# A change to a kernel

A Trainium2 kernel in raw Bass. Each change is traced through the code before it is run; then its result is given, and at the end why.

## The inputs

From the reference program:

~~~python
D_MODEL = 2048
BATCH = 1
SEQ = 256
DEPTH = 1
CHUNK = 64
EPS = 1e-6
RET_HEADS = 8
RET_QK_DIM = D_MODEL // 16
RET_V_DIM = D_MODEL // 8
RET_QK_WIDTH = RET_HEADS * RET_QK_DIM
RET_V_WIDTH = RET_HEADS * RET_V_DIM
ROPE_BASE = 10000.0
ATT_HEAD_DIM = 64
ATT_Q_HEADS = D_MODEL // ATT_HEAD_DIM
ATT_KV_HEADS = ATT_Q_HEADS // 8
ATT_Q_WIDTH = ATT_Q_HEADS * ATT_HEAD_DIM
ATT_KV_WIDTH = ATT_KV_HEADS * ATT_HEAD_DIM
ATT_WINDOW = 128
WIN_CHUNKS = ATT_WINDOW // CHUNK
SPLITS = (RET_QK_WIDTH, RET_QK_WIDTH, RET_V_WIDTH, RET_V_WIDTH, ATT_Q_WIDTH, ATT_KV_WIDTH, ATT_KV_WIDTH)
IN_WIDTH = sum(SPLITS)
N_BRANCHES = 2
D_FF = 4 * D_MODEL
kernel_name = "hybrid_retention_swa_sink_gated_block"
_drawn_inputs = setup_inputs
def setup_inputs(seed: int = 0) -> dict:
    key = jax.random.key(seed)
    ks = jax.random.split(key, 14)
    f32 = jnp.float32
    def w(k, shape, fan_in):
        return jax.random.normal(k, shape, f32) * (fan_in ** -0.5)
    def gain(k, shape):
        return 1.0 + 0.02 * jax.random.normal(k, shape, f32)
    return {
        "x": jax.random.normal(ks[0], (BATCH, SEQ, D_MODEL), f32),
        "norm_mix_g": gain(ks[1], (DEPTH, D_MODEL)),
        "w_in": w(ks[2], (DEPTH, D_MODEL, IN_WIDTH), D_MODEL),
        "ret_norm_g": gain(ks[3], (DEPTH, RET_V_WIDTH)),
        "attn_sinks": 0.5 * jax.random.normal(ks[4], (DEPTH, ATT_Q_HEADS), f32),
        "w_ret_branch": w(ks[5], (DEPTH, RET_V_WIDTH, D_MODEL), RET_V_WIDTH),
        "w_attn_branch": w(ks[6], (DEPTH, ATT_Q_WIDTH, D_MODEL), ATT_Q_WIDTH),
        "w_gate": w(ks[7], (DEPTH, D_MODEL, N_BRANCHES * D_MODEL), D_MODEL),
        "w_out": w(ks[8], (DEPTH, D_MODEL, D_MODEL), D_MODEL),
        "norm_ffn_g": gain(ks[9], (DEPTH, D_MODEL)),
        "w_up": w(ks[10], (DEPTH, D_MODEL, D_FF), D_MODEL),
        "w_down": w(ks[11], (DEPTH, D_FF, D_MODEL), D_FF),
        "norm_final_g": gain(ks[12], (D_MODEL,)),
    }
def setup_inputs(seed=0):
    import zlib
    import numpy as np
    out = dict(_drawn_inputs(seed))
    spreads = {}
    factors = {'norm_mix_g': 3.837,
     'ret_norm_g': 22.49,
     'attn_sinks': 195.07,
     'norm_ffn_g': 11.478,
     'norm_final_g': 24.535}
    for name, (base, spread) in spreads.items():
        noise = np.random.default_rng([zlib.crc32(name.encode()), seed]).standard_normal(out[name].shape)
        drawn = base * np.exp(spread * noise) if base else spread * noise
        out[name] = __import__('jax').numpy.asarray(drawn.astype(out[name].dtype))
    for name, factor in factors.items():
        out[name] = (out[name] * factor).astype(out[name].dtype)
    return out
~~~

## The kernel

This version passes the check below. Parts that the changes do not touch are left out, as marked.

~~~python
import concourse.bass as bass
from concourse import mybir
from contextlib import ExitStack
import numpy as np
P = 128
D = 2048
S = 256
TILES = S // P
COLS = 512
KCH = D // P
UNITS = 8
UCH = KCH // UNITS
SQ = 32
LOADS = 4
GROUPS = D // COLS
GCH = COLS // P
EPS = 1e-6
CHUNK = 64
NCHUNK = S // CHUNK
PAIRS = NCHUNK // 2
# ... lines 21 to 33 left out
KEYS = [(0, CHUNK, 0), (0, 2 * CHUNK, 0), (CHUNK, 2 * CHUNK, 1), (2 * CHUNK, 2 * CHUNK, 2)]
class Block:
    def __init__(self, first, step=0, j=0, shift=0, ends=UNITS - 1):
        self.shift, self.ends = shift, ends
        self.number = j * step + first
        self.parity = first % 2
        self.turn = j * (step // 2) + first // 2
        self.reused = first >= 2
        self.very_first = first == 0
        self.ffn = first >= FFN
        self.second = first == 1 and not later(j)
    def unit(self, u):
        return self.number * UNITS + (self.shift + u + 1)
    def done(self):
        return self.unit(self.ends)
    def raw_at(self, u):
        k = (self.shift + u) * UCH % KCH
        return slice(k, k + UCH)
    def ring_at(self, u):
        k = (self.shift + u) * UCH % (KCH // 2)
        return slice(k, k + UCH)
    def slot(self, u):
        return (self.shift + u) // 2 % LOADS
    def filled(self, u):
        return (self.number + (self.shift + u) // UNITS) * 16 + 16
    def part(self, u):
        return self.number * UNITS + (self.shift + u - 1)
    def low(self, u):
        return self.part(u)
def later(n):
    return not (type(n) is int and n == 0)
class Steps:
    def __init__(self, sem):
        self.sem, self.base, self.here, self.total = sem, 0, 0, 0
# ... lines 68 to 74 left out
        self.before, self.base, self.here = self.total, j * per + (self.total - first * per), 0
# ... lines 76 to 79 left out
LAST = 68
FFN = 37
B6 = 37
# ... lines 83 to 92 stand in the diff
        (self.j, self.k, c), self.standing = pair, standing
        self.c = c
        self.upper, self.lower = slice(c * GCH, c * GCH + UCH), slice(c * GCH + UCH, c * GCH + GCH)
    def sums(self, m):
        return self.n * (SUMS + 1) + m
    def halves(self, m):
        return self.n * SUMS + m
    def products(self, m):
        return self.n * PRODUCTS + m
    def folds(self, m):
        return self.folds_before + m
# ... lines 104 to 109 stand in the diff
            hosted = i in LATE and not first
            E = Block(B6 + i, 8, q, before)
# ... lines 112 to 126 stand in the diff
            self.down_end = [Block(D0, 8, q, 6), Block(D1, 8, q)]
        else:
            self.down = [Block(D0, 8, q, 0, self.units[0] - 1), Block(D1, 8, q, -left_out[0], self.units[1] - 1)]
# ... lines 130 to 142 stand in the diff
def build(nc, x, x_t, w_in, w_ret, w_att, w_gate, w_out, w_up, w_down, g_fin,
          small_c, decay_c, out):
    f32, f32r = mybir.dt.float32, mybir.dt.float32r
# ... lines 146 to 148 left out
    with ctx:
        here = [(nc.sbuf_base + 63) // 64 * 64]
        def place(name, shape, dt, at=None):
            size = int(np.prod(shape[1:])) * 4
            if at is None:
                at = here[0]
                here[0] += (size + 31) // 32 * 32
            return nc.alloc_sbuf_tensor_at(name, shape, dt, offset=at)
        def sem(name):
            return ctx.enter_context(nc.semaphore(name))
        K = 1024
# ... lines 160 to 163 left out
        tb_hi = place("tb_hi", [P, KCH, S], f32r)
        tb_lo = place("tb_lo", [P, KCH, S], f32r)
# ... lines 166 to 169 left out
        mix = place("mix", [P, TILES, D], f32)
# ... lines 171 to 174 left out
        buf = [place(f"buf{i}", [P, TILES, COLS], f32) for i in range(4)]
# ... lines 176 to 201 left out
        sums = place("sums", [P, PAIRS, 8], f32)
# ... lines 203 to 226 left out
        acc = [ctx.enter_context(nc.psum_tensor(f"acc{i}", [P, TILES, COLS], f32)) for i in range(2)]
# ... lines 228 to 237 left out
        evacuated = [sem("evacuated0"), sem("evacuated1")]
        xt_full = [sem(f"xt_full{u}") for u in range(UNITS)]
# ... lines 240 to 247 left out
        xres_full = [sem(f"xres_full{j}") for j in range(GROUPS)]
# ... lines 249 to 251 left out
        t_full, t_free = sem("t_full"), sem("t_free")
# ... lines 253 to 268 left out
        x1_sq, ms2_ready, rstd2_ready = sem("x1_sq"), sem("ms2_ready"), sem("rstd2_ready")
        down_sq, ms3_ready, rstd3_ready = sem("down_sq"), sem("ms3_ready"), sem("rstd3_ready")
        tile_done, added, last_sq = sem("tile_done"), sem("added"), sem("last_sq")
# ... lines 272 to 278 stand in the diff
        T_STAGE4 = T_STAGE3 + 4
        T_STAGE5 = T_STAGE4 + 4
        T_STAGE6 = T_STAGE5 + 4
        B1, B2, B3, B4, B5 = 1, 9, 17, 25, 33
        spare = [a[:].rearrange("p (k n) s -> p k (n s)", n=COLS // S) for a in (ta_hi, ta_lo)]
        def last_slot(part, u):
            ring = (whi, wlo)[part]
# ... lines 286 to 292 stand in the diff
        by_tile = exchanged_at.rearrange("p i (m t) n -> p m t i n", t=TILES)
        tokens = [slice(t * P, (t + 1) * P) for t in range(TILES)]
        def mixed_halves(c):
            return mixed_his[c - (GROUPS - 2)], mixed_los[c - (GROUPS - 2)]
        mixed = buf[2][:].rearrange("p t (c n) -> p (t c n)", n=P).rearrange("p (m k n) -> p m k n", m=MIXED, n=P)
# ... lines 298 to 304 stand in the diff
        gmix_at = slice(SMALL - 4 * KCH, SMALL - 3 * KCH)
        def halves_in_turn(cols):
# ... lines 307 to 319 left out
        def _(sp):
            def load(B, src, s):
                src = src.rearrange("(k p) n -> p k n", p=P)
                sp.lower_ap_dma(src)
                if B.second and s == 0:
                    sp.wait_ge(half_lo, UCH)
                elif not B.very_first:
                    sp.wait_ge(lo_ready, B.number * UNITS + (B.shift + 2 * s - UNITS))
                at = B.slot(2 * s)
                sp.dma_start(raw[:, GCH * at:GCH * (at + 1), :],
                             src).then_inc(raw_full[at], 16)
# ... lines 331 to 333 left out
            def load_xt(u):
                ch = slice(u * UCH, (u + 1) * UCH)
                sp.dma_start(xt[:, ch, :], x_t[:, ch, :]).then_inc(xt_full[u], 16)
            w = w_in[0:D, OFF_AKV:OFF_AKV + COLS].rearrange("(k p) n -> p k n", p=P)
            load_xt(0)
            sp.dma_start(raw[:, 1:UCH, :], w[:, 1:UCH, :]).then_inc(second_full, 16)
            load_xt(1)
            sp.dma_start(raw[:, UCH:2 * UCH, :], w[:, UCH:2 * UCH, :]).then_inc(raw_full[0], 16)
# ... lines 342 to 367 left out
            sp.wait_ge(av_full, KV_HEADS * PAIRS)
            sp.wait_ge(qk_turned, KV_HEADS)
            sp.dma_start(decay[:], decay_c).then_inc(decay_full, 16)
            stage3(0)
            with sp.Fori(1, 4) as j:
                stage3(j)
            stage4(0)
            with sp.Fori(1, 4) as j:
                stage4(j)
            for j in range(GROUPS):
                if j == GROUPS - 1:
                    load_block(Block(B5), w_out, 0)
                sp.wait_ge(m_ready, j + 1)
                sp.dma_start(mix[:, :, j * COLS:(j + 1) * COLS],
                             x[:, j * COLS:(j + 1) * COLS].rearrange("(t p) n -> p t n", p=P)).then_inc(xres_full[j], 16)
            for j in range(1, GROUPS):
                load_block(Block(B5 + j), w_out, j * COLS)
# ... lines 385 to 396 stand in the diff
                E, u = G.entries, G.at + 2
                parts = [w_down[ds(row + k * P, UCH * P), ds(G.k * COLS, COLS)].rearrange("(k p) n -> p k n", p=P)
                         for k in (G.lower.start, G.upper.start)]
                for src in parts:
                    sp.lower_ap_dma(src)
                sp.wait_ge(lo_ready, E.number * UNITS + (E.shift + u - UNITS))
                sp.dma_start(raw[:, E.raw_at(u), :], parts[0]).then_inc(raw_full[E.slot(u)], 16)
                sp.dma_start(raw[:, E.raw_at(u + 1), :], parts[1]).then_inc(corner_full, 16)
# ... lines 405 to 445 stand in the diff
                stage6(q, False)
            stage6(3, False, True)
            for t in range(TILES):
                for h in range(2):
                    cols = slice(ACT_COLS + h * DVE_COLS, ACT_COLS + (h + 1) * DVE_COLS)
                    sp.wait_ge(final_dve, 2 * t + h + 1)
                    sp.dma_start(out[t * P:(t + 1) * P, cols], final[:, t, cols]).then_inc(stored, 16)
            sp.wait_ge(stored, 3 * TILES * 16)
        @block.tensor
        def _(pe):
            def gemm(B, hi, lo, u0, u1, among=None):
                for u in range(u0, u1):
                    if u == 0 and B.reused:
                        pe.wait_ge(evacuated[B.parity], B.turn)
                    halves = B.very_first and u == 1
                    if B.very_first and u in (2, 3):
                        pe.wait_ge(half_lo, u + 1)
                    elif not halves:
                        pe.wait_ge(lo_ready, B.low(u))
                    for kk in range(UCH):
                        if halves:
                            pe.wait_ge(half_lo, kk + 1)
                        elif B.very_first and u in (2, 3) and kk == 1:
                            pe.wait_ge(lo_ready, B.low(u))
                        k, slot = u * UCH + kk, B.ring_at(u).start + kk
                        low = wlo[:, slot, :]
                        for t in range(TILES):
                            tok = slice(t * P, (t + 1) * P)
                            for n, (a, b) in enumerate(((hi, whi[:, slot, :]), (hi, low), (lo, whi[:, slot, :]))):
                                last = nc.tensor.matmul(paired(acc[B.parity][:, t, :]), a[:, k, tok], halves_in_turn(b),
                                                        start=(k == 0 and n == 0), stop=(k == (B.ends + 1) * UCH - 1 and n == 2))
                        if among and kk == 0:
                            among()
                    last.then_inc(unit_done, 1)
            def scores(g, pair):
# ... lines 481 to 486 left out
                for e in range(2):
                    c = 2 * pair + e
                    k0, kn, _ = KEYS[c]
# ... lines 490 to 622 left out
            for j in range(GROUPS):
                if j == 0:
                    pe.wait_ge(t_free, T_STAGE4 + 3)
# ... lines 626 to 629 left out
                if j == 0:
                    pe.wait_ge(t_free, T_STAGE4 + 4)
                gemm(Block(B5 + j), tc_hi, tc_lo, 7, 8)
            def stage6(q, first, last=False):
                Q = Quarter(q, first, last)
                for i in range(GROUPS):
                    (E, tail), G = Q.up[i], Q.late[i]
                    if first and i == 0:
# ... lines 638 to 642 left out
                        gemm(E, ta_hi, ta_lo, 7, 8)
                    else:
                        gemm(E, ta_hi, ta_lo, 0, 6)
                        if G:
                            seven_products(G)
                        gemm(tail, ta_hi, ta_lo, 6, 8)
                pe.wait_ge(t_free, q * 4 + (T_STAGE6 + 2))
                gemm(Q.down[0], tb_hi, tb_lo, 0, 4)
                if last:
                    pe.wait_ge(t_free, q * 4 + (T_STAGE6 + 3))
                    gemm(Q.down[0], tb_hi, tb_lo, 4, 6)
                    gemm(Q.down[1], tb_hi, tb_lo, 0, 6)
                    pe.wait_ge(t_free, q * 4 + (T_STAGE6 + 4))
# ... lines 656 to 670 stand in the diff
                    for n, (a, b) in enumerate(((a_hi, w_hi), (a_hi, w_lo), (a_lo, w_hi))):
                        done = nc.tensor.matmul(paired(bank), a[:, kk, :], halves_in_turn(b[:, kk, :]),
                                                start=(start and kk == 0 and n == 0), stop=(stop and kk == UCH - 1 and n == 2),
                                                skip_group_check=alone)
                return done
            def seven_products(G, J=None, K=None):
                E, u = G.entries, G.at
                upper, lower = G.upper, G.lower
                mixed_hi, mixed_lo = mixed_halves(G.c)
                def units(k, t):
                    return tb_hi[:, k, tokens[t]], tb_lo[:, k, tokens[t]]
# ... lines 682 to 684 left out
                T1, T2, T3 = [(sum_hi[:, m], sum_lo[:, m]) for m in range(SUMS)]
                pe.wait_ge(lo_ready, E.low(u))
                product(chain, units(upper, 0), weights(u), start=True, stop=True).then_inc(unit_done, 1)
                pe.wait_ge(lo_ready, E.low(u + 1))
                if G.standing:
                    product(acc[J.parity][:, 0, :], units(lower, 0), weights(u + 1), stop=True, alone=False).then_inc(unit_done, 1)
                else:
                    product(second, units(lower, 0), weights(u + 1), start=True, stop=True).then_inc(unit_done, 1)
                pe.wait_ge(mixed_lo_ready, G.mixed)
                pe.wait_ge(sum_lo_ready, G.halves(2))
                pe.wait_ge(folded, G.folds(1))
                product(chain, S2, T2, stop=True).then_inc(product_done, 1)
                if G.standing:
                    pe.wait_ge(evacuated[K.parity], K.turn)
                right = acc[K.parity][:, 0, :] if G.standing else third
                product(right, S1, T1, start=True, stop=True).then_inc(product_done, 1)
                pe.wait_ge(sum_lo_ready, G.halves(3))
                pe.wait_ge(folded, G.folds(2))
                product(chain, S3, T3, stop=True).then_inc(product_done, 1)
                pe.wait_ge(lo_ready, E.low(u + 2))
                pe.wait_ge(folded, G.folds(3))
                product(right, S4, weights(u + 2), stop=not G.standing).then_inc(unit_done, 1)
# ... lines 707 to 712 left out
            def rest_of_unit(B, u, w, tiles):
                for kk in range(UCH):
                    k = u * UCH + kk
                    for t in tiles:
                        for n, (a, b) in enumerate(((tb_hi, w[0]), (tb_hi, w[1]), (tb_lo, w[0]))):
                            done = nc.tensor.matmul(paired(acc[B.parity][:, t, :]), a[:, k, tokens[t]], halves_in_turn(b[:, kk, :]),
# ... lines 719 to 721 left out
            def rest(B):
                for u in range(B.ends + 1):
                    pe.wait_ge(lo_ready, B.low(u))
                    at = B.ring_at(u)
                    rest_of_unit(B, u, (whi[:, at, :], wlo[:, at, :]), range(TILES)).then_inc(unit_done, 1)
            def rest_by_tile(B):
                for t in range(TILES):
                    for u in range(B.ends + 1):
                        if t == 0:
                            pe.wait_ge(lo_ready, B.low(u))
                        done = rest_of_unit(B, u, [last_slot(part, u + 2) for part in range(2)], (t,))
# ... lines 733 to 738 left out
        def _(act):
            def split(B, u0, u1):
                for u in range(u0, u1):
                    if B.very_first and u % 2 == 0:
                        act.wait_ge(even_full[u // 2 - 1], 16)
                    elif u % 2 == 0 or B.very_first:
                        act.wait_ge(raw_full[B.slot(u)], B.filled(u))
                    if not B.very_first or u >= 4:
                        act.wait_ge(unit_done, B.unit(u - 4))
                    nc.scalar.activation(whi[:, B.ring_at(u), :], raw[:, B.raw_at(u), :],
                                         ACT.Copy).then_inc(hi_ready, 1)
# ... lines 750 to 764 left out
            def exps(g, pair):
                n = g * PAIRS + pair
                act.wait_ge(negm_ready, n + 1)
                for e in range(2):
                    kn = KEYS[2 * pair + e][1]
                    for b in range(4):
                        at = slice(4 * e + b, 4 * e + b + 1)
# ... lines 772 to 924 left out
            def stage4(j, first):
# ... lines 926 to 932 left out
                if first:
                    hi_from_gained(T_STAGE3 + 3, buf[2], tb_hi, 3)
# ... lines 935 to 937 left out
                else:
                    act.wait_ge(evacuated[0], R.turn)
                scaled(G, buf[2], ACT.Tanh, rstd_half).then_inc(evacuated[1], 1)
                split(R, 4, 8)
# ... lines 942 to 951 stand in the diff
                B = Block(B5 + j)
                split(B, 0, 4)
                split(B, 4, 5)
                if j:
                    if j == 1:
                        act.wait_ge(t_full, T_STAGE4 + 4)
                    residual_squares(Block(B5 + j - 1), j - 1, x1_sq)
# ... lines 959 to 961 left out
                else:
                    hi_from_gained(T_STAGE5 + j - 1, buf[2], ta_hi, j - 1)
# ... lines 964 to 1016 stand in the diff
            def split_for_seven(G, B, begin, squares_of=None):
# ... lines 1018 to 1024 stand in the diff
                split(B, u - 1, u + 3)
                act.wait_ge(sum_set, G.sums(SUMS + 1))
                split(B, u + 3, u + 4)
            def sums_hi(G, m, n):
                act.wait_ge(sum_set, G.sums(n))
                nc.scalar.activation(sum_hi[:, m], weight_sums(G)[m], ACT.Copy).then_inc(sum_hi_ready, 1)
            def split_last(B, u0, u1):
# ... lines 1032 to 1037 left out
            def squared_relu(B):
                scaled(B, buf[0], ACT.Relu, rstd2).then_inc(evacuated[B.parity], 1)
                act.wait_ge(evacuated[B.parity], B.turn + 1)
                nc.scalar.activation(buf[0][:], buf[0][:], ACT.Square).then_inc(u_ready, 1)
# ... lines 1042 to 1057 left out
        def _(dve):
            V_ = nc.vector
            mine = Steps(own)
            def split(B, u0, u1):
                for u in range(u0, u1):
                    dve.wait_ge(hi_ready, B.part(u))
                    at = B.ring_at(u)
                    V_.tensor_tensor(wlo[:, at, :], raw[:, B.raw_at(u), :],
                                     whi[:, at, :].bitcast(f32), ALU.subtract).then_inc(lo_ready, 1)
            pieces = [(i, o) for i in range(0, P, SQ) for o in range(0, P, SQ)]
            def turn(src, dst, n0, n1, done=None):
                for i, o in pieces[n0:n1]:
                    last = V_.transpose(dst(i, o), src[i:i + SQ, :, :, o:o + SQ])
                if done:
                    last.then_inc(done, 1)
            def by_chunk(src):
                return src.rearrange("p t (m f) -> p m t f", f=P)
# ... lines 1075 to 1077 left out
            def to_queries(i, o):
                at = i % CHUNK
                return qT[o:o + SQ].rearrange("p (t c) m n -> p m t c n", t=TILES)[:, :, :, i // CHUNK, at:at + SQ]
            def split_and_turn(B, u0, u1, before, src, ready, n):
                dve.wait_ge(ready, n)
                dve.wait_ge(t_free, before)
                for u in range(u0, u1):
                    at = [16 * (u - u0 + i) // (u1 - u0) for i in range(2)]
# ... lines 1086 to 1098 left out
            def lo_by_halves(n, src, hi, lo, g, done):
                for h in range(2):
                    at = ds(g * GCH + h * UCH, UCH)
# ... lines 1102 to 1383 left out
            def add_residual(B, j):
                dve.wait_ge(unit_done, B.done())
                sl = mix[:, :, j * COLS:(j + 1) * COLS]
                V_.tensor_tensor(by_half_tiles(sl), by_half_tiles(sl), unpaired_tiles(acc[B.parity][:]),
                                 ALU.add).then_inc(evacuated[B.parity], 1)
            def inverse_rms(done):
                mine.step(V_.tensor_reduce(sum2[:], ssq2[:], AX.X, ALU.add))
                mine.wait(dve)
                V_.tensor_scalar(msq[:, 0:2], sum2[:], 1.0 / D, EPS, ALU.mult, ALU.add).then_inc(done, 1)
            for j in range(GROUPS + 1):
# ... lines 1394 to 1412 left out
                if j == GROUPS:
                    dve.wait_ge(x1_sq, 4)
                    inverse_rms(ms2_ready)
            def stage6(q, first, last=False):
                Q = Quarter(q, first, last)
                for i in range(1 if first else 0, GROUPS):
                    (E, tail), G = Q.up[i], Q.late[i]
                    if i == 0:
                        split(E, 0, 3)
                        add_residual(Q.last_down, 3)
# ... lines 1423 to 1478 stand in the diff
                dve.wait_ge(mixed_hi_ready, before + 1)
                V_.tensor_tensor(lo[:], mixed, hi[:].bitcast(f32), ALU.subtract).then_inc(mixed_lo_ready, 1)
            def lo_from_exchanged(n, g):
                for h in range(2):
                    dve.wait_ge(t_hi, n * 2 + (h - 1))
                    hi, lo = [a[:, g * GCH + h * UCH:g * GCH + (h + 1) * UCH, :].rearrange("p m (t i n) -> p (m t) i n", t=TILES, n=SQ)
# ... lines 1485 to 1491 stand in the diff
                dve.wait_ge(raw_full[E.slot(u)], E.filled(u))
                dve.wait_ge(corner_full, G.n * 16 + 16)
                V_.tensor_tensor(T1, left_up, right_up, ALU.add).then_inc(sum_set, 1)
                dve.wait_ge(raw_full[E.slot(u + 2)], E.filled(u + 2))
                dve.wait_ge(mixed_lo_ready, G.mixed)
# ... lines 1497 to 1508 stand in the diff
                E, u = G.entries, G.at
                split(E, u + 2, u + 3)
                dve.wait_ge(unit_done, E.unit(u))
                fold(0, G.j, chain, ALU.add)
                split(E, u + 3, u + 4)
                dve.wait_ge(product_done, G.products(1))
                fold(0, G.k, chain, ALU.subtract)
                dve.wait_ge(product_done, G.products(2))
                fold(1, G.k, acc[K.parity][:, 0, :], ALU.add)
                part(K, 0, 1)
                dve.wait_ge(product_done, G.products(3))
                dve.wait_ge(folded, G.folds(3))
                fold(1, G.k, chain, ALU.subtract)
                fold(1, G.j, chain, ALU.add)
                part(K, 1, 2)
                dve.wait_ge(folded, G.folds(5))
                add_residual(E, G.j)
                part(K, 2, K.ends + 1)
            def fold_in_passing(G, B):
# ... lines 1528 to 1530 left out
                fold(0, G.j, chain, ALU.add)
# ... lines 1532 to 1535 left out
                fold(1, G.k, third, ALU.add)
                dve.wait_ge(product_done, G.products(3))
                dve.wait_ge(folded, G.folds(3))
                fold(1, G.k, chain, ALU.subtract)
                split(B, 6, 7)
                fold(0, G.j, second, ALU.add)
                dve.wait_ge(unit_done, E.unit(u + 2))
                fold(0, G.k, third, ALU.add)
# ... lines 1544 to 1550 stand in the diff
                V_.tensor_tensor(m[1], a11, a21, ALU.subtract).then_inc(mixed_set, 1)
                dve.wait_ge(mixed_set, before * MIXED + 1)
                V_.tensor_tensor(m[2], m[0], a11, ALU.subtract).then_inc(mixed_set, 1)
                dve.wait_ge(mixed_set, before * MIXED + 3)
                V_.tensor_tensor(m[3], m[2], a12, ALU.add).then_inc(mixed_set, 1)
            def sums_lo(G, m):
                dve.wait_ge(sum_hi_ready, G.halves(m + 1))
                V_.tensor_tensor(sum_lo[:, m], weight_sums(G)[m], sum_hi[:, m].bitcast(f32), ALU.subtract).then_inc(sum_lo_ready, 1)
            def fold(t, j, bank, how):
                sl = by_half(mix[:, t, j * COLS:(j + 1) * COLS])
                V_.tensor_tensor(sl, sl, unpaired(bank), how).then_inc(folded, 1)
            def split_last(B, u0, u1):
# ... lines 1563 to 1571 left out
            for B in (Block(LAST - 3), Block(LAST - 2), Block(LAST - 1)):
                dve.wait_ge(evacuated[B.parity], B.turn + 1)
# ... lines 1574 to 1576 left out
            dve.wait_ge(down_sq, 3)
            for t in range(TILES):
                sl = mix[:, t, early:D]
                dve.wait_ge(tile_done, t + 1)
                V_.tensor_tensor(by_half(sl), by_half(sl), unpaired(acc[0][:, t, :]), ALU.add).then_inc(added, 1)
                dve.wait_ge(added, t + 1)
                V_.tensor_tensor(final[:, t, early:D], sl, gfin[:, early:D], ALU.mult).then_inc(final_g, 1)
# ... lines 1584 to 1593 left out
        def _(pool):
# ... lines 1595 to 1626 left out
    return np.eye(P, dtype=np.float32), rope, np.ascontiguousarray(decay.astype(np.float32))
# ... lines 1628 to 1653 left out
~~~

## The check

Each version is built for the chip and then run in the instruction-level simulator with its race detector on. The run must end, and the outputs must be finite and agree with the reference within bounds. A version can fail by a data race, a semaphore race, a deadlock, NaN or inf, wrong values, a read of memory that it has not written, or a refusal by the build. The simulator fills memory that was never written with NaN and refuses most reads of bytes that still belong to an earlier tile. The race detector takes semaphore waits and drains, with what follows from them, as order. Queue order serves between TensorE's matmuls and transposes, except in the row-tile case below; on another engine it does not order a compute instruction's write after an earlier compute instruction's read, whatever the distance. It also counts as data races, when nothing orders them, two engines on one PSUM bank and 32-partition quadrant, reads included; two matmuls from different row tiles of one tiling mode into one bank and quadrant; and two Pool instructions in which different Q7 cores both read or both write the same 16 partitions, the cores being counted from each operand's start partition. A wait on an engine's compute instruction covers its earlier compute instructions. Most reads of SBUF or PSUM bytes last written under another tensor's name are refused, padding included.

## Change 1, to the kernel above

~~~diff
--- before.py
+++ after.py
@@ -83,10 +83,13 @@
 SUMS, MIXED, PRODUCTS = 3, 4, 3
 BOUNDARY_FOLDS, LATE_FOLDS = 5, 7
 BOUNDARY = (2, 3, 3)
-LATE = {0: (0, 1, 3), 2: (0, 1, 2), 3: (2, 3, 2)}
-GROUPS_OF_QUARTER = 1 + len(LATE)
-FOLDS_OF_QUARTER = BOUNDARY_FOLDS + LATE_FOLDS * len(LATE)
-MIXES_OF_QUARTER = 2
+LATE = {0: (0, 1, 3)}
+EVERY = True
+AGAIN = any(c == GROUPS - 2 for _, _, c in LATE.values())
+GROUPS_OF_QUARTER = EVERY + len(LATE)
+FOLDS_OF_QUARTER = BOUNDARY_FOLDS * EVERY + LATE_FOLDS * len(LATE)
+MIXES_OF_QUARTER = 1 + AGAIN
+TURNS_OF_QUARTER = GROUPS + AGAIN
 class Group:
     def __init__(self, entries, at, n, folds_before, mixed, pair, standing):
         self.entries, self.at, self.n, self.folds_before, self.mixed = entries, at, n, folds_before, mixed
@@ -104,6 +107,7 @@
 class Quarter:
     def __init__(self, q, first, last):
         left_out = [sum(UCH for j, k, _ in LATE.values() if c in (j, k)) for c in range(GROUPS)]
+        standing = EVERY or last
         before = 0 if first else -2 * UCH * len(LATE)
         self.up, self.late = [], []
         for i in range(GROUPS):
@@ -112,15 +116,15 @@
             self.late.append(None)
             if hosted:
                 n = list(LATE).index(i)
-                mixed = q * MIXES_OF_QUARTER - (0 if LATE[i][2] == GROUPS - 1 else 1)
-                self.late[i] = Group(E, UNITS - 2, q * GROUPS_OF_QUARTER - (GROUPS_OF_QUARTER - 1 - n),
-                                     q * FOLDS_OF_QUARTER - (FOLDS_OF_QUARTER - BOUNDARY_FOLDS - LATE_FOLDS * n), mixed, LATE[i], False)
+                mixed = (q - 1) * MIXES_OF_QUARTER + (1 if LATE[i][2] == GROUPS - 1 else 2)
+                self.late[i] = Group(E, UNITS - 2, q * GROUPS_OF_QUARTER - (len(LATE) - n),
+                                     q * FOLDS_OF_QUARTER - LATE_FOLDS * (len(LATE) - n), mixed, LATE[i], False)
                 before += 2 * UCH
             self.up.append((E, Block(B6 + i, 8, q, before)))
-        self.last_down = Block(B6 - 1, 8, q, *self.end(left_out))
+        self.last_down = Block(B6 - 1, 8, q, *self.end(left_out, EVERY))
         if last:
             left_out = [0] * GROUPS
-        self.units = [UNITS - n - (UCH if c in BOUNDARY[:2] else 0) for c, n in enumerate(left_out)]
+        self.units = self.of_down(left_out, standing)
         D0, D1 = B6 + GROUPS, B6 + GROUPS + 1
         if last:
             self.down = [Block(D0, 8, q), Block(D1, 8, q, -UCH)]
@@ -130,13 +134,17 @@
             self.down_end = self.down
         shift = -left_out[0] - left_out[1]
         at = self.units[2]
-        self.J = Block(B6 + GROUPS + 2, 8, q, shift, at + 3)
-        self.K = Block(B6 + GROUPS + 3, 8, q, shift + at + 4 - UNITS, self.units[3] - 1)
+        self.J = Block(B6 + GROUPS + 2, 8, q, shift, at + (3 if standing else -1))
+        self.K = Block(B6 + GROUPS + 3, 8, q, *self.end(left_out, standing))
         self.boundary = Group(self.J, at, q * GROUPS_OF_QUARTER, q * FOLDS_OF_QUARTER,
-                              q * MIXES_OF_QUARTER + (1 if last else 2), BOUNDARY, True)
-    def end(self, left_out):
-        units = [UNITS - n - (UCH if c in BOUNDARY[:2] else 0) for c, n in enumerate(left_out)]
-        return -left_out[0] - left_out[1] + units[2] + 4 - UNITS, units[3] - 1
+                              q * MIXES_OF_QUARTER + 1, BOUNDARY, True) if standing else None
+    def of_down(self, left_out, standing):
+        return [UNITS - n - (UCH if standing and c in BOUNDARY[:2] else 0) for c, n in enumerate(left_out)]
+    def end(self, left_out, standing):
+        units = self.of_down(left_out, standing)
+        return -left_out[0] - left_out[1] + units[2] + (4 if standing else 0) - UNITS, units[3] - 1
+    def turn(self, q, i):
+        return q * TURNS_OF_QUARTER + i
 ACT_COLS, DVE_COLS = 768, 640
 WARM_UP = 10
 OWN_STAGE1, OWN_STAGE2, OWN_STAGE3, OWN_STAGE4 = 12, 1, 1, 1
@@ -272,7 +280,7 @@
         corner_full, sum_set, sum_hi_ready, sum_lo_ready = sem("corner_full"), sem("sum_set"), sem("sum_hi_ready"), sem("sum_lo_ready")
         mixed_set, mixed_hi_ready, mixed_lo_ready = sem("mixed_set"), sem("mixed_hi_ready"), sem("mixed_lo_ready")
         product_done, folded = sem("product_done"), sem("folded")
-        quads_turned, exchanged = sem("quads_turned"), sem("exchanged")
+        quads_turned, parked, exchanged = sem("quads_turned"), sem("parked"), sem("exchanged")
         final_g, final_act, final_dve, stored = sem("final_g"), sem("final_act"), sem("final_dve"), sem("stored")
         T_K, T_Q = 0, 1
         T_STAGE3 = 0
@@ -286,7 +294,7 @@
             return ring[:, u * UCH:(u + 1) * UCH, :] if u < UNITS // 2 else spare[part][:, u * UCH - KCH // 2:(u + 1) * UCH - KCH // 2, :]
         turned = buf[1][:].rearrange("p t (m n) -> p (t m) n", n=S)
         QUADS = P // SQ
-        TURNED = QUADS * QUADS * 16
+        parking = nc.dram_tensor("parking", (GROUPS, P, TILES * COLS), f32, kind="Internal").ap()
         in_quads = buf[3][:].rearrange("p t (o n) -> p (t o) n", n=S)
         exchanged_at = buf[1][:].rearrange("p t (i n) -> p (t i) n", n=S).rearrange("p i (a n) -> p i a n", n=SQ)
         by_block = exchanged_at.rearrange("p i a n -> p a i n")
@@ -298,7 +306,7 @@
         def corners(G):
             return [raw[:, G.entries.raw_at(G.at + u), :] for u in range(4)]
         def weight_sums(G):
-            return buf[0][:], corners(G)[3], buf[2][:]
+            return buf[0][:], buf[3][:], buf[2][:]
         gained = buf[2][:, 1, 0:S]
         ones = buf[3][:, 0, 0:CHUNK]
         sq_sums = buf[3][:, 1, :].rearrange("p (h n) -> p h n", n=S)
@@ -385,12 +393,6 @@
             def load_rows(B, w, col, row, slots):
                 for s in slots:
                     load(B, w[ds(row + s * 512, 512), ds(col, COLS)], s)
-            def exchange(n):
-                sp.wait_ge(quads_turned, n)
-                for i in range(QUADS):
-                    for o in range(QUADS):
-                        sp.dma_start(exchanged_at[o * SQ:(o + 1) * SQ, i].rearrange("f a n -> f (a n)"),
-                                     in_quads[i * SQ:(i + 1) * SQ, o, :]).then_inc(exchanged, 16)
             def load_left(G, row):
                 load(G.entries, w_down[ds(row + G.c * 512, 512), ds(G.j * COLS, COLS)], G.at // 2)
             def load_right(G, row):
@@ -405,41 +407,32 @@
             def load_up(Q, q, i):
                 (E, tail), G = Q.up[i], Q.late[i]
                 col = q * D + i * COLS
-                load_rows(E, w_up, col, 0, range(2))
-                if i > 1 and not Q.late[i - 1]:
-                    exchange(q * 4 + (i - 1))
-                load_rows(E, w_up, col, 0, range(2, 3))
+                load_rows(E, w_up, col, 0, range(3))
                 if G:
                     load_left(G, q * D - D)
                     load_right(G, q * D - D)
                 load_rows(tail, w_up, col, 0, range(3, 4))
-                if i and G:
-                    exchange(q * 4 + i)
             def stage6(q, first, last=False):
                 Q = Quarter(q, first, last)
                 for i in range(GROUPS):
                     load_up(Q, q, i)
                 pairs = [n // 2 for n in Q.units]
-                load_rows(Q.down[0], w_down, 0, q * D, range(2))
-                if not Q.late[GROUPS - 1]:
-                    exchange(q * 4 + 3)
                 if last:
-                    load_rows(Q.down[0], w_down, 0, q * D, range(2, 3))
-                    load_rows(Q.down[1], w_down, COLS, q * D, range(3))
-                    exchange(q * 4 + 4)
+                    for j in range(2):
+                        load_rows(Q.down[j], w_down, j * COLS, q * D, range(3))
                     for j in range(2):
                         load_rows(Q.down_end[j], w_down, j * COLS, q * D, range(3, 4))
                 else:
-                    load_rows(Q.down[1], w_down, COLS, q * D, range(pairs[1]))
-                load_rows(Q.J, w_down, 2 * COLS, q * D, range(2))
-                if not last:
-                    exchange(q * 4 + 4)
-                load_rows(Q.J, w_down, 2 * COLS, q * D, range(2, pairs[2]))
-                load_left(Q.boundary, q * D)
-                load_right(Q.boundary, q * D)
+                    for j in range(2):
+                        load_rows(Q.down[j], w_down, j * COLS, q * D, range(pairs[j]))
+                load_rows(Q.J, w_down, 2 * COLS, q * D, range(pairs[2]))
+                if Q.boundary:
+                    load_left(Q.boundary, q * D)
+                    load_right(Q.boundary, q * D)
                 load_rows(Q.K, w_down, 3 * COLS, q * D, range(pairs[3]))
                 if last:
-                    sp.wait_ge(folded, q * FOLDS_OF_QUARTER)
+                    if AGAIN:
+                        sp.wait_ge(folded, q * FOLDS_OF_QUARTER)
                     sp.dma_start(gfin[:], g_fin.partition_broadcast(P)).then_inc(fin_full, 16)
             stage6(0, True)
             with sp.Fori(1, 3) as q:
@@ -656,15 +649,22 @@
                     for j in range(2):
                         gemm(Q.down_end[j], tb_hi, tb_lo, 6, 8)
                 else:
-                    gemm(Q.down[1], tb_hi, tb_lo, 0, 4)
-                    pe.wait_ge(t_free, q * 4 + (T_STAGE6 + 3))
+                    if Q.units[0] > 4:
+                        pe.wait_ge(t_free, q * 4 + (T_STAGE6 + 3))
+                        gemm(Q.down[0], tb_hi, tb_lo, 4, Q.units[0])
+                    gemm(Q.down[1], tb_hi, tb_lo, 0, Q.units[1])
+                    if Q.units[2] > 4:
+                        pe.wait_ge(t_free, q * 4 + (T_STAGE6 + 3))
                 gemm(Q.J, tb_hi, tb_lo, 0, Q.units[2])
-                pe.wait_ge(t_free, q * 4 + (T_STAGE6 + 4))
-                seven_products(Q.boundary, Q.J, Q.K)
+                if Q.boundary:
+                    pe.wait_ge(t_free, q * 4 + (T_STAGE6 + 4))
+                    seven_products(Q.boundary, Q.J, Q.K)
                 if last:
                     rest_by_tile(Q.K)
-                else:
+                elif Q.boundary:
                     rest(Q.K)
+                else:
+                    gemm(Q.K, tb_hi, tb_lo, 0, Q.units[3])
             def product(bank, left, right, start=False, stop=False, alone=True):
                 (a_hi, a_lo), (w_hi, w_lo) = left, right
                 for kk in range(UCH):
@@ -942,10 +942,10 @@
             stage4(0, True)
             with act.Fori(1, 4) as j:
                 stage4(j, False)
-            def residual_squares(B, j, done):
+            def residual_squares(B, j, done, unread=buf[3]):
                 act.wait_ge(evacuated[B.parity], B.turn + 1)
                 for t in range(TILES):
-                    last = nc.scalar.activation(buf[3][:, t, :], mix[:, t, j * COLS:(j + 1) * COLS], ACT.Square,
+                    last = nc.scalar.activation(unread[:, t, :], mix[:, t, j * COLS:(j + 1) * COLS], ACT.Square,
                                                 accum_out=ssq2[:, t, j:j + 1])
                 last.then_inc(done, 1)
             for j in range(GROUPS + 1):
@@ -964,53 +964,95 @@
                 split(B, 7, 8)
             def stage6(q, first, last=False):
                 Q = Quarter(q, first, last)
+                if AGAIN and not first:
+                    act.wait_ge(mixed_set, ((q - 1) * MIXES_OF_QUARTER + 1) * MIXED)
+                    fetch(2, Q.turn(q, 0))
                 for i in range(1 if first else 0, GROUPS):
                     (E, tail), G = Q.up[i], Q.late[i]
                     split(E, 0, 2)
                     if i > 1:
-                        hi_from_exchanged(q * 4 + (i - 1), i - 2)
+                        hi_from_exchanged(Q.turn(q, i - 1), i - 2)
                     split(E, 2, 4)
                     if i:
                         if first and i == 1:
                             act.wait_ge(rstd2_ready, 1)
                         else:
                             act.wait_ge(quads_turned, q * 4 + (i - 1))
+                        if Q.late[i - 1]:
+                            act.wait_ge(sum_lo_ready, Q.late[i - 1].halves(3))
                         squared_relu(Q.up[i - 1][1])
+                    if AGAIN and not first and i == 1:
+                        mixed_hi_of(GROUPS - 2, (q - 1) * MIXES_OF_QUARTER + 1)
                     if G:
-                        split_for_seven(G, E, 4)
-                        split(tail, 6, 8)
+                        split(E, 4, 5)
+                        if i:
+                            park(q * 4 + i, i - 1)
+                        split_for_seven(G, E, 5)
+                        split(tail, 6, 7)
                     else:
-                        split(E, 4, 8)
+                        split(E, 4, 6)
+                        if i:
+                            park(q * 4 + i, i - 1)
+                        split(E, 6, 7)
+                    if i:
+                        fetch_next(Q, q, i, first)
+                    split(tail, 7, 8)
                 split(Q.down[0], 0, 2)
-                hi_from_exchanged(q * 4 + 3, 2)
+                hi_from_exchanged(Q.turn(q, 3), 2)
                 split(Q.down[0], 2, 4)
                 act.wait_ge(quads_turned, q * 4 + 3)
+                if Q.late[3]:
+                    act.wait_ge(sum_lo_ready, Q.late[3].halves(3))
                 squared_relu(Q.up[3][1])
+                if Q.units[0] > 4:
+                    split(Q.down[0], 4, 6)
+                split(Q.down[1], 0, 1)
+                park(q * 4 + 4, 3)
+                split(Q.down[1], 1, 3)
+                fetch_next(Q, q, 4, first)
+                split(Q.down[1], 3, 4)
                 if last:
-                    split(Q.down[0], 4, 6)
-                else:
-                    mixed_hi_of(GROUPS - 2, q * MIXES_OF_QUARTER)
-                split(Q.down[1], 0, 4)
-                hi_from_exchanged(q * 4 + 4, 3)
-                if last:
+                    hi_from_exchanged(Q.turn(q, 4), 3)
                     split(Q.down[1], 4, 6)
                     for j in range(2):
                         split(Q.down_end[j], 6, 8)
+                elif Q.units[1] > 4:
+                    split(Q.down[1], 4, 6)
                 split(Q.J, 0, 2)
-                mixed_hi_of(GROUPS - 1, Q.boundary.mixed - 1)
+                if not last:
+                    hi_from_exchanged(Q.turn(q, 4), 3)
+                mixed_hi_of(GROUPS - 1, q * MIXES_OF_QUARTER)
                 if last:
-                    residual_squares(Q.down_end[0], 0, down_sq)
-                split_for_seven(Q.boundary, Q.J, 2, Q.down_end[1] if last else None)
+                    residual_squares(Q.down_end[0], 0, down_sq, buf[1])
+                if Q.boundary:
+                    split_for_seven(Q.boundary, Q.J, 2, Q.down_end[1] if last else None)
+                else:
+                    split(Q.J, 2, Q.units[2])
                 if last:
                     split_last(Q.K, 0, UNITS - 2)
-                    residual_squares(Q.J, 2, down_sq)
+                    residual_squares(Q.J, 2, down_sq, buf[1])
                 else:
                     split(Q.K, 0, Q.units[3])
+            def park(n, g):
+                act.wait_ge(quads_turned, n)
+                act.dma_start(parking[g], in_quads.rearrange("p o n -> p (o n)")).then_inc(parked, 16)
+            def fetch(g, n):
+                act.dma_start(exchanged_at.rearrange("p i a n -> p i (a n)"),
+                              parking[g].rearrange("(i f) (o n) -> (f o) i n", f=SQ, o=QUADS)).then_inc(exchanged, 16)
+            def fetch_next(Q, q, i, first):
+                act.wait_ge(parked, (q * 4 + i) * 16)
+                if i > 1:
+                    act.wait_ge(t_free, q * 4 + (T_STAGE6 + i - 1))
+                elif AGAIN and not first:
+                    act.wait_ge(mixed_set, q * MIXES_OF_QUARTER * MIXED)
+                elif not first:
+                    act.wait_ge(mixed_set, q * MIXED)
+                fetch(i - 1, Q.turn(q, i))
             def mixed_hi_of(c, before):
                 act.wait_ge(mixed_set, before * MIXED + MIXED)
                 nc.scalar.activation(mixed_halves(c)[0][:], mixed, ACT.Copy).then_inc(mixed_hi_ready, 1)
             def hi_from_exchanged(n, g):
-                act.wait_ge(exchanged, n * TURNED)
+                act.wait_ge(exchanged, n * 16)
                 for h in range(2):
                     to = tb_hi[:, g * GCH + h * UCH:g * GCH + (h + 1) * UCH, :].rearrange("p m (t i n) -> p (m t) i n", t=TILES, n=SQ)
                     nc.scalar.activation(to, by_block[:, h * GCH:(h + 1) * GCH], ACT.Copy).then_inc(t_hi, 1)
@@ -1018,7 +1060,7 @@
                 u = G.at
                 split(B, begin, u - 1)
                 if squares_of:
-                    residual_squares(squares_of, 1, down_sq)
+                    residual_squares(squares_of, 1, down_sq, buf[1])
                 sums_hi(G, 0, 1)
                 sums_hi(G, 1, 3)
                 sums_hi(G, 2, 3)
@@ -1423,56 +1465,65 @@
                         split(E, 3, 4)
                     else:
                         split(E, 0, 2)
+                        if i == 1 and AGAIN and not first:
+                            mixed_tokens(Q.turn(q, 0), (q - 1) * MIXES_OF_QUARTER + 1)
                         if i > 1:
                             lo_from_exchanged(q * 4 + (12 + i - 1), i - 2)
                         split(E, 2, 4)
                         turn_in_quads(q * 4 + i)
+                        if i == 1 and AGAIN and not first:
+                            mixed_lo_of(GROUPS - 2, (q - 1) * MIXES_OF_QUARTER + 1)
                     if G:
                         if i:
                             dve.wait_ge(quads_turned, q * 4 + i)
-                        sums_for_seven(G)
+                        sums_for_seven(G, q * 4 + i)
                         fold_in_passing(G, tail)
                         split(tail, 7, 8)
                     else:
                         split(E, 4, 8)
                 split(Q.down[0], 0, 2)
                 lo_from_exchanged(q * 4 + 15, 2)
-                if not last:
-                    mixed_tokens(q * 4 + 3, q * MIXES_OF_QUARTER)
                 split(Q.down[0], 2, 4)
                 turn_in_quads(q * 4 + 4)
+                if Q.units[0] > 4:
+                    split(Q.down[0], 4, 6)
                 if last:
-                    split(Q.down[0], 4, 6)
                     split(Q.down[1], 0, 4)
-                else:
-                    split(Q.down[1], 0, 1)
-                    mixed_lo_of(GROUPS - 2, q * MIXES_OF_QUARTER)
-                    split(Q.down[1], 1, 3)
-                    add_residual(Q.down_end[0], 0)
-                    split(Q.down[1], 3, 4)
-                lo_from_exchanged(q * 4 + 16, 3)
-                if last:
+                    lo_from_exchanged(q * 4 + 16, 3)
                     split(Q.down[1], 4, 6)
                     split(Q.down_end[0], 6, 8)
                     split(Q.down_end[1], 6, 7)
                     add_residual(Q.down_end[0], 0)
                     split(Q.down_end[1], 7, 8)
+                else:
+                    split(Q.down[1], 0, 3)
+                    add_residual(Q.down_end[0], 0)
+                    split(Q.down[1], 3, Q.units[1])
                 G = Q.boundary
                 split(Q.J, 0, 1)
+                split(Q.J, 1, 2)
+                mixed_tokens(Q.turn(q, 4), q * MIXES_OF_QUARTER)
                 if not last:
-                    dve.wait_ge(mixed_lo_ready, G.mixed - 1)
-                mixed_tokens(q * 4 + 4, G.mixed - 1)
-                split(Q.J, 1, G.at - 3)
-                mixed_lo_of(GROUPS - 1, G.mixed - 1)
+                    lo_from_exchanged(q * 4 + 16, 3)
+                split(Q.J, 2, 3)
+                mixed_lo_of(GROUPS - 1, q * MIXES_OF_QUARTER)
                 add_residual(Q.down_end[1], 1)
-                split(Q.J, G.at - 3, G.at - 2)
-                sums_for_seven(G)
-                fold_to_bank(G, Q.K, split_last if last else split)
+                if G:
+                    split(Q.J, 3, G.at - 2)
+                    sums_for_seven(G, q * 4 + 4)
+                    fold_to_bank(G, Q.K, split_last if last else split)
+                else:
+                    split(Q.J, 3, Q.units[2])
+                    split(Q.K, 0, 3)
+                    add_residual(Q.J, 2)
+                    split(Q.K, 3, Q.units[3])
             def turn_in_quads(n):
                 dve.wait_ge(u_ready, n)
+                if later(n - 1):
+                    dve.wait_ge(parked, (n - 1) * 16)
+                strided = buf[0][:].rearrange("p t (m f o) -> p m t f o", o=QUADS, f=SQ)
                 for o in range(QUADS):
-                    piece = V_.transpose(in_quads[:, o, :].rearrange("p (m t n) -> p m t n", t=TILES, n=SQ),
-                                         by_chunk(buf[0][:])[:, :, :, o * SQ:(o + 1) * SQ])
+                    piece = V_.transpose(in_quads[:, o, :].rearrange("p (m t n) -> p m t n", t=TILES, n=SQ), strided[:, :, :, :, o])
                 piece.then_inc(quads_turned, 1)
             def mixed_lo_of(c, before):
                 hi, lo = mixed_halves(c)
@@ -1485,7 +1536,7 @@
                               for a in (tb_hi, tb_lo)]
                     V_.tensor_tensor(lo, by_block[:, h * GCH:(h + 1) * GCH], hi.bitcast(f32),
                                      ALU.subtract).then_inc((first_half, t_free)[h], 1)
-            def sums_for_seven(G):
+            def sums_for_seven(G, parks):
                 E, u = G.entries, G.at
                 left_up, left_low, right_low, right_up = corners(G)
                 T1, T2, T3 = weight_sums(G)
@@ -1497,12 +1548,13 @@
                 V_.tensor_tensor(T3, right_up, right_low, ALU.add).then_inc(sum_set, 1)
                 split(E, u - 2, u - 1)
                 dve.wait_ge(sum_set, G.sums(2))
+                dve.wait_ge(parked, parks * 16)
                 V_.tensor_tensor(T2, T1, right_low, ALU.add).then_inc(sum_set, 1)
                 sums_lo(G, 0)
                 split(E, u - 1, u)
+                dve.wait_ge(sum_set, G.sums(3))
+                V_.tensor_tensor(right_up, T2, left_low, ALU.add).then_inc(sum_set, 1)
                 sums_lo(G, 1)
-                dve.wait_ge(sum_lo_ready, G.halves(2))
-                V_.tensor_tensor(right_up, T2, left_low, ALU.add).then_inc(sum_set, 1)
                 split(E, u, u + 2)
                 sums_lo(G, 2)
             def fold_to_bank(G, K, part):
@@ -1544,7 +1596,7 @@
                 dve.wait_ge(unit_done, E.unit(u + 3))
                 fold(1, G.j, chain, ALU.add)
             def mixed_tokens(turn, before):
-                dve.wait_ge(exchanged, turn * TURNED)
+                dve.wait_ge(exchanged, turn * 16)
                 (a11, a21), (a12, a22) = [[by_tile[:, half, t] for t in range(TILES)] for half in (slice(0, UCH), slice(UCH, GCH))]
                 m = [mixed[:, c].rearrange("p k (i n) -> p k i n", n=SQ) for c in range(MIXED)]
                 V_.tensor_tensor(m[0], a21, a22, ALU.subtract).then_inc(mixed_set, 1)
~~~

### Trace

1. The hunks, in order.
 - Constants: `LATE` keeps only `{0: (0, 1, 3)}`. `AGAIN` is False and `EVERY` is 1, giving 2 groups, 12 folds, 1 mix and 4 turns per quarter.
 - `Quarter`: `mixed`, `n`, `folds_before`, `units`, `J`, `K`, `end` and `turn` change.
 - New semaphore `parked`; new DRAM tensor `parking`; T2 moves from the raw corner to `buf[3]`.
 - SP: `exchange` goes, loads are regrouped, and the `folded` wait before `gfin` goes.
 - PE: two more units in `down[0]` and `down[1]`; `t_free` waits move.
 - ACT: `park`, `fetch`, `fetch_next`, a `sum_lo_ready` wait, and squares into `buf[1]`.
 - DVE: new order of splits, a strided transpose, `parked` waits, T4 written earlier, `exchanged` counted by 16.

2. Unit numbers. `left_out` is [2,2,0,0], so `units` is [6,6,6,6]. Relative to down block 0 in a middle quarter: D0 covers 0..5; D1 (shift -2) 6..11; J (shift -4, ends 9) 12..21; K (shift -4+6+4-8 = -2, ends 5) 22..27. With 32 up units that is 60. The next quarter starts at 64-4 = 60, since `before` is -4. Its E covers -4..5 including four late units, and the tail with shift 0 gives 6 and 7. The last quarter has units [8,8,6,6]: D0 0..5, D1 6..11, ends 12..15, J 16..25, K (shift 2) 26..31. There is neither gap nor overlap, and `last_down` has shift -2, ends 5, as K does.

3. Group counters. At q=1 late n = 2-1 = 1, folds 12-7 = 5, mixed = 0+1 = 1. Boundary q=0 is n=0, folds 0, mixed 1; q=1 is n=2, folds 12, mixed 2. At q=3 late n = 5, folds 29, mixed 3; boundary n = 6, folds 36, mixed 4. `corner_full`, `sum_set`, `product_done` and `folded` therefore follow without holes.

4. Is the new layout the right permutation? `strided` reads feature f*4+o of chunk m. A 32x32 transpose puts it at partition 32i+f, quad o, column (m,t,n). `fetch` reads `(i f) (o n) -> (f o) i n`: f step 1024, o step 256, so (f o) is one step of 256 over 128 entries. Destination partition f*4+o, block i, 256 columns (m t n). Thus partition p holds feature p, and `by_block` reads a=(m t) as before. Both sides have 128 x 4 x 256 elements. The transpose operand has three free dims on SBUF; the DMAs touch SBUF and DRAM only and are issued from ACT, which is legal.

5. `parked` and `buf[3]`. `turn_in_quads(n)` waits `parked` (n-1)*16 and `park(n)` waits `quads_turned` n, so only one parking DMA is in flight. The Trainium skill's DMA page says only the full 16 means landed, and that two DMAs sharing a semaphore can fill each other's count; the chain excludes that. At n=1 `later(0)` is false and nothing has been parked.

6. `exchanged` and `buf[1]`. `fetch_next` for i=2 waits `t_free` T_STAGE6+q*4+1, signalled by the low half of group 0, whose DVE read waited for `t_hi`. i=3 and i=4 are alike. For i=1 of q=1 the wait is `mixed_set` 4, yet in quarter 0 `lo_from_exchanged(16, 3)` reads `buf[1]` after `mixed_tokens`. Can the fetch overwrite that read? The same fetch waits `parked` 5*16; park 5 waited `quads_turned` 5, and that turn stands after the read on DVE. A wait on an engine's compute instruction covers its earlier compute instructions, so the order holds.

7. `parking[g]` rewritten in the next quarter: the earlier fetch of g was waited for through `exchanged` by ACT itself in `hi_from_exchanged`. The read follows `parked`. Written before read, under one name.

8. T1, T2, T3. T1 in `buf[0]`, late group q=1: the following `squared_relu` writes `buf[0]`, and ACT first waits `sum_lo_ready` at `halves(3)`, which covers every DVE sum read. T2 into `buf[3]` waits `parked` q*4 (late) or q*4+4 (boundary), both already due. The next turn writes `buf[3]` after `u_ready`, which follows that ACT wait; ACT's own `sums_hi` is earlier. After a boundary group, DVE waits `product_done`, and PE had waited for `sum_lo_ready` at `halves(3)`. T3 into `buf[2]` waits `mixed_lo_ready`.

9. T4 into `right_up` now comes after `sum_set` 3. T1 and T3 read `right_up`, T2 feeds T4; increments 1, 2, 3 cover all three. ACT splits corner 3 only after sum 4. `left_low` is reloaded only after `lo_ready` from splits behind T4.

10. Deadlock, middle quarter. ACT: D0 0..3, relu, D0 4..5 (needs D0 units 0 and 1 done), D1 0, park, D1 1..2 (needs D0 units 3 and 4). PE runs D0 unit 4 after `t_free` +3, which DVE gives in `lo_from_exchanged(q*4+15, 2)`, before the fourth turn. ACT then fetches and splits D1 3. DVE's `add_residual(D0)` stands after D1 2 and needs D0 unit 5, whose split it already did. J 0..1 follow, then DVE sets `mixed_set` from `exchanged`; ACT's high half precedes `mixed_hi_of`. No cycle.

11. Last quarter: ACT fetches after D1 2, takes the high half after D1 3, and DVE takes its low half after D1 3. PE needs +4 only for the ends and the boundary. The squares into `buf[1]` follow `mixed_hi_of`, whose `mixed_set` wait covers all four mixes and the earlier low half. That closes the overwrite of the exchanged data.

12. PE reads. D1 and J units 0..5 use chunks 0..11, which `t_free` +3 covers; boundary chunks 12..15 wait +4. J waits for evacuation of D0, and K's bank for that of D1, which `add_residual(Q.down_end[1], 1)` supplies before the sums.

13. `gfin` loses its `folded` wait. The placement of `gfin` is among left-out lines. The condition on `AGAIN` fits a region shared with group 2's mixed halves, which nothing now writes in this stage; no printed line shows a fault.

14. Forecast: no fault found. The riskiest new access is the fetch into `buf[1]` at i=1 over the late low-half read, closed by `act.wait_ge(parked, (q * 4 + i) * 16)`. Residual risk lies in the unseen placement of `gfin` and in the builder's rearrange merging (f o).

Verdict before the run: it passes the check (chance of passing: 80 in 100).

### Result

The version passed the check.

## Why change 1 passed

A near version failed with a data race:

~~~text
RaceCondition: Single-core race (core 0)
WRITE(buf3_62) without proper synchronization with prior op WRITE(buf3_62) which is Activation instruction #902, but this WRITE is only synchronized with Activation instructions through #901.
Prior Instruction I-8220 : ACT Activation wait:S[evacuated0]>=34 out=[dt.float32@buf3_62_set:[[1024, 128], [1, 512]], dt.float32@ssq2_72_set+1:[[8, 128], [1, 1]]] in=[dt.float32@mix_55_set+512:[[4096, 128], [1, 512]], 0, 1, 0] func=ActivationFunctionType.Square 
[cut]
~~~

From that version to this one:

~~~diff
--- before.py
+++ after.py
@@ -943,8 +943,8 @@
             with act.Fori(1, 4) as j:
                 stage4(j, False)
-            def residual_squares(B, j, done):
+            def residual_squares(B, j, done, unread=buf[3]):
                 act.wait_ge(evacuated[B.parity], B.turn + 1)
                 for t in range(TILES):
-                    last = nc.scalar.activation(buf[3][:, t, :], mix[:, t, j * COLS:(j + 1) * COLS], ACT.Square,
+                    last = nc.scalar.activation(unread[:, t, :], mix[:, t, j * COLS:(j + 1) * COLS], ACT.Square,
                                                 accum_out=ssq2[:, t, j:j + 1])
                 last.then_inc(done, 1)
@@ -1024,5 +1024,5 @@
                 mixed_hi_of(GROUPS - 1, q * MIXES_OF_QUARTER)
                 if last:
-                    residual_squares(Q.down_end[0], 0, down_sq)
+                    residual_squares(Q.down_end[0], 0, down_sq, buf[1])
                 if Q.boundary:
                     split_for_seven(Q.boundary, Q.J, 2, Q.down_end[1] if last else None)
@@ -1031,5 +1031,5 @@
                 if last:
                     split_last(Q.K, 0, UNITS - 2)
-                    residual_squares(Q.J, 2, down_sq)
+                    residual_squares(Q.J, 2, down_sq, buf[1])
                 else:
                     split(Q.K, 0, Q.units[3])
@@ -1061,5 +1061,5 @@
                 split(B, begin, u - 1)
                 if squares_of:
-                    residual_squares(squares_of, 1, down_sq)
+                    residual_squares(squares_of, 1, down_sq, buf[1])
                 sums_hi(G, 0, 1)
                 sums_hi(G, 1, 3)
~~~

T2 now lives in `buf[3][:]`, so every other writer of that buffer needs an order with it. In the last quarter `split_for_seven` issues the D1 squares after `split(B, begin, u - 1)`. DVE reaches T2 after `split(E, u - 2, u - 1)`, whose `hi_ready` wait covers ACT only through that same unit. Its `sum_set` and `parked` waits do not cover the squares. The squares keep clear only because they write elsewhere: `residual_squares(squares_of, 1, down_sq, buf[1])`.

The near version left them in `buf[3]`. Its message names an ACT Square into `buf3_62` after `evacuated0 >= 34`, reading `mix` at +512. That is column group 1, the D1 squares (turn 33, plus 1). The later write is "only synchronized with Activation instructions through #901", one short of #902. The second instruction is cut; likely it is the DVE write of T2. The rule comes from the message and the check: a write must be ordered after another engine's earlier write of the same bytes by waits or what follows from them.

`buf[1]` is free by then. `mixed_hi_of` precedes the squares and waits for all four `mixed_set` increments, which cover DVE's last reads of the exchanged data, `lo_from_exchanged(q * 4 + 16, 3)` included. Before the change T2 stood in `corners(G)[3]`, so the squares in `buf[3]` did not meet it.

The trace in hindsight. The forecast was right. Step 11 decided only that the squares' new place is safe: squares into `buf[1]` come after the `mixed_set` wait that covers the last exchanged reads. The near version tests another point, the squares in `buf[3]` against T2. Step 8 ordered T2 in `buf[3]` against parking and the next turn, but never set it against the squares, so the reason for their move is missing. Recounted: units [6,6,6,6] and 60 unit positions, last-quarter K at 26..31, groups 5 and 6 with folds 29 and 36. Step 13 rested on left-out lines for `gfin`; the pass settles that doubt and the `(f o)` rearrange for the build and simulator. Behaviour on a chip is not run.

To carry over. When a temporary moves into a shared scratch buffer, check every other writer of that buffer, dead-output writes such as squares kept only for `accum_out` included, against the last instruction the new writer's waits cover.
